# A change to a kernel

A Trainium2 kernel in raw Bass. Each change is traced through the code before it is run; then its result is given, and at the end why.

## The inputs

From the reference program:

~~~python
D_MODEL = 2048
BATCH = 1
SEQ = 256
DEPTH = 2
PLE_DIM = 256
D_A = D_MODEL // 2
A_GROUPS = 8
CONV_A_WIDTH = 31
D_B = D_MODEL // 2
RG_HEADS = 8
RG_HEAD_DIM = D_B // RG_HEADS
CONV_B_WIDTH = 4
RG_C = 8.0
SB_HEADS = 16
SB_HEAD_DIM = D_MODEL // SB_HEADS
BLOCK_Q = 128
D_FF = 4 * D_MODEL
N_EVEN = (DEPTH + 1) // 2
N_ODD = DEPTH // 2
EPS = 1e-6
D_IN_REC = 2 * D_A + 2 * D_B
kernel_name = "hybrid_conformer_rglru_stickbreaking_trunk"
_drawn_inputs = setup_inputs
def setup_inputs(seed: int = 0) -> dict:
    key = jax.random.key(seed)
    ks = jax.random.split(key, 32)
    f32 = jnp.float32
    nrm = lambda k, shape, fan_in: jax.random.normal(k, shape, f32) * (fan_in ** -0.5)
    gain = lambda k, shape: 1.0 + 0.05 * jax.random.normal(k, shape, f32)
    small = lambda k, shape: 0.02 * jax.random.normal(k, shape, f32)
    a_c = jax.random.uniform(ks[16], (N_EVEN, D_B), f32, 0.9, 0.999)
    a0 = a_c ** (1.0 / RG_C)
    rg_lambda = jnp.log(a0) - jnp.log1p(-a0)
    return {
        "x": jax.random.normal(ks[0], (BATCH, SEQ, D_MODEL), f32),
        "p": jax.random.normal(ks[1], (DEPTH, BATCH, SEQ, PLE_DIM), f32),
        "norm_mix_g": gain(ks[2], (DEPTH, D_MODEL)),
        "norm_mlp_g": gain(ks[3], (DEPTH, D_MODEL)),
        "norm_ple_g": gain(ks[4], (DEPTH, D_MODEL)),
        "norm_f_g": gain(ks[5], (D_MODEL,)),
        "w_in_rec": nrm(ks[6], (N_EVEN, D_MODEL, D_IN_REC), D_MODEL),
        "conv_a_w": nrm(ks[7], (N_EVEN, CONV_A_WIDTH, D_A), CONV_A_WIDTH),
        "conv_a_b": small(ks[8], (N_EVEN, D_A)),
        "ln_a_g": gain(ks[9], (N_EVEN, D_A)),
        "ln_a_b": small(ks[10], (N_EVEN, D_A)),
        "conv_b_w": nrm(ks[11], (N_EVEN, CONV_B_WIDTH, D_B), CONV_B_WIDTH),
        "conv_b_b": small(ks[12], (N_EVEN, D_B)),
        "w_rg_a": nrm(ks[13], (N_EVEN, RG_HEADS, RG_HEAD_DIM, RG_HEAD_DIM), RG_HEAD_DIM),
        "b_rg_a": small(ks[14], (N_EVEN, D_B)),
        "w_rg_x": nrm(ks[15], (N_EVEN, RG_HEADS, RG_HEAD_DIM, RG_HEAD_DIM), RG_HEAD_DIM),
        "b_rg_x": small(ks[17], (N_EVEN, D_B)),
        "rg_lambda": rg_lambda,
        "w_out_rec": nrm(ks[18], (N_EVEN, D_A + D_B, D_MODEL), D_A + D_B),
        "w_qkv": nrm(ks[19], (N_ODD, D_MODEL, 3 * D_MODEL), D_MODEL),
        "w_o_attn": nrm(ks[20], (N_ODD, D_MODEL, D_MODEL), D_MODEL),
        "w_mlp_up": nrm(ks[21], (DEPTH, D_MODEL, D_FF), D_MODEL),
        "w_mlp_down": nrm(ks[22], (DEPTH, D_FF, D_MODEL), D_FF),
        "w_ple_proj": nrm(ks[23], (DEPTH, PLE_DIM, D_MODEL), PLE_DIM),
        "w_ple_gate": nrm(ks[24], (DEPTH, D_MODEL, D_MODEL), D_MODEL),
    }
def setup_inputs(seed=0):
    import zlib
    import numpy as np
    out = dict(_drawn_inputs(seed))
    spreads = {}
    factors = {'norm_ple_g': 7.326, 'conv_a_b': 3.157, 'ln_a_b': 6.832, 'b_rg_a': 52.824, 'b_rg_x': 29.04}
    for name, (base, spread) in spreads.items():
        noise = np.random.default_rng([zlib.crc32(name.encode()), seed]).standard_normal(out[name].shape)
        drawn = base * np.exp(spread * noise) if base else spread * noise
        out[name] = __import__('jax').numpy.asarray(drawn.astype(out[name].dtype))
    for name, factor in factors.items():
        out[name] = (out[name] * factor).astype(out[name].dtype)
    return out
~~~

## The kernel

This version passes the check below. Parts that the changes do not touch are left out, as marked.

~~~python
from contextlib import ExitStack
import concourse.bass as bass
from concourse import mybir
P = 128
D = 2048
T = 256
FF = 4 * D
PLE = 256
DA = D // 2
DB = D // 2
CA = 31
CB = 4
DH = 128
NT = D // P
NG = D // T
CHUNK = 1024
NRAW = 4
NSPL = 8
EPS = 1e-6
PAD_A = CA - 1
PAD_B = CB - 1
XRP = PAD_B + T + 1
ALU = mybir.AluOpType
ACT = mybir.ActivationFunctionType
# ... lines 25 to 32 stand in the diff
G_OUTA, C_OUTA = 32, 87
G_MLP0, C_MLP0 = 40, 103
G_GATE0, C_GATE0 = 104, 359
G_QKV, C_QKV = 112, 391
G_PLE1, C_PLE1 = 136, 487
G_OUT1, C_OUT1 = 144, 492
G_MLP1, C_MLP1 = 152, 524
G_GATE1, C_GATE1 = 216, 780
# ... lines 41 to 48 stand in the diff
CONV_A_B = CONV_A_W + 8 * CA
LN_G = CONV_A_B + 8
LN_B = LN_G + 8
CONV_B_W = LN_B + 8
CONV_B_B = CONV_B_W + 8 * CB
RG_BA = CONV_B_B + 8
RG_BX = RG_BA + 8
LAMBDA = RG_BX + 8
NPAR = LAMBDA + 8
def trunk(nc, xT, pT, par, w_in, w_rg_a, w_rg_x, w_out, w_qkv, w_o, w_up, w_down, w_proj, w_gate, outT):
    with ExitStack() as ctx:
        def sb(name, shape, dt=F32):
            return ctx.enter_context(nc.sbuf_tensor(name, shape, dt))
        def sem(name):
            return ctx.enter_context(nc.semaphore(name))
        raw = sb("raw", [P, NRAW, 4, 256])
        spl = sb("spl", [P, NSPL, 4, 2, 256], F32R)
        h = sb("h", [P, NT, T])
        cross = sb("cross", [P, 2, T])
        tv = sb("tv", [P, 2, T])
        nacc = sb("nacc", [P, T])
# ... lines 70 to 76 left out
        onesA = sb("onesA", [P, P])
        epsb = sb("epsb", [P, 1])
# ... lines 79 to 81 left out
        XA = sb("XA", [P, NT, 2, T], F32R)
        with nc.sbuf_tensor("glu", [P, 8, PAD_A + T], F32) as glu, \
                nc.sbuf_tensor("xrp", [P, 2, XRP], F32) as xrp, \
                nc.sbuf_tensor("rest", [P, 8 * 2 * T - 8 * (PAD_A + T) - 2 * XRP], F32), \
                nc.sbuf_tensor("rg", [P, 8, 2, T], F32) as rg:
            pass
        XB = sb("XB", [P, NT, 2, T], F32R)
        with nc.sbuf_tensor("qk0", [P, 2, 2, 2, T], F32R) as qk0, nc.sbuf_tensor("v0", [P, 2, 2, T], F32R) as v0, \
# ... lines 90 to 95 stand in the diff
                nc.sbuf_tensor("dg", [P, NDG, P], F32) as dg, nc.sbuf_tensor("ident", [P, P], F32) as ident:
            pass
        qk1 = sb("qk1", [P, 2, 2, 2, T], F32R)
# ... lines 99 to 102 left out
        ps = ctx.enter_context(nc.psum_tensor("ps", [P, 4, 512], F32))
        Z = ctx.enter_context(nc.psum_tensor("Z", [P, 2, 512], F32))
        O = ctx.enter_context(nc.psum_tensor("O", [P, 2, 512], F32))
        raw_landed = [sem(f"raw_landed{i}") for i in range(NRAW)]
        hi_ready = sem("hi_ready")
        lo_ready = sem("lo_ready")
        chunk_used = sem("chunk_used")
# ... lines 110 to 113 left out
        sum_ready = sem("sum_ready")
# ... lines 115 to 120 left out
        stat_ready = sem("stat_ready")
# ... lines 122 to 133 left out
        glu_ready = sem("glu_ready")
        conv_step = sem("conv_step")
        dg_ready = sem("dg_ready")
        dg_used = sem("dg_used")
        conv_taken = sem("conv_taken")
        xr_step = sem("xr_step")
        xr_hi = sem("xr_hi")
        xr_tiles = sem("xr_tiles")
        gr_scaled = sem("gr_scaled")
        gr_ready = sem("gr_ready")
        rg_done = sem("rg_done")
        rg_cross = sem("rg_cross")
        rg_sum = sem("rg_sum")
        rg_act = sem("rg_act")
        rg_vec = sem("rg_vec")
        ln_part = sem("ln_part")
        ln_stat = sem("ln_stat")
        ln_act = sem("ln_act")
        ln_vec = sem("ln_vec")
# ... lines 153 to 176 left out
        yb_tiles = sem("yb_tiles")
        ya_tiles = sem("ya_tiles")
# ... lines 179 to 183 left out
        def bcast(ap, n):
            return ap.unsqueeze(1).broadcast_to([P, n, ap.shape[-1]])
        def par_col(c):
            return params[:, bass.ds(c, 1)]
# ... lines 188 to 191 left out
        def _(sp):
# ... lines 193 to 196 left out
            def load_group(m, it, w, col, row0=0, rows=(0, 4, 8, 12)):
                for j, r in enumerate(rows):
                    src = w[bass.ds(row0 + r * P, 4 * P), bass.ds(col, 256)]
                    load(m + j, it, src.rearrange("(t p) n -> p t n", p=P))
# ... lines 201 to 221 left out
            for k in range(4):
                sp.dma_start(h[:, 4 * k:4 * k + 4, :], xT[4 * k * P:(4 * k + 4) * P, :].rearrange(
                    "(t p) n -> p t n", p=P)).then_inc(x_landed[k], 16)
                if k == 0:
                    sp.dma_start(params[:, :], par).then_inc(par_landed, 16)
# ... lines 227 to 240 stand in the diff
            half_square(C_OUTB, w_out[0], DA)
            load_ple(C_PLE0, 0)
            half_square(C_OUTA, w_out[0], 0)
# ... lines 244 to 259 left out
        def _(pool):
# ... lines 261 to 271 left out
            pool.affine_select(out=ident[:, :], in_=y2[:, 0:P], compare_op=ALU.is_equal, fill=0.0, base=0,
                               pattern=[[-1, P]], channel_multiplier=1)
            pool.affine_select(out=mask[:, :], in_=tl[:, 1, 0:P], compare_op=ALU.is_gt, fill=0.0, base=0,
# ... lines 275 to 281 stand in the diff
                n_ = len(rows)
                for j in range(n_):
                    if mid is not None and j == n_ // 2:
                        mid()
                    if tiles is not None:
                        pe.wait_ge(*tiles[j])
                    pe.wait_ge(lo_ready, it * 8 + (m + j + 1))
                    w = spl[:, (m + j) % NSPL, :, :, :]
                    for q in range(4):
                        kt = rows[j] + q
                        first, last = j == 0 and q == 0, j == n_ - 1 and q == 3
                        for o in range(2):
                            c = slice(o * P, (o + 1) * P)
                            if tokens_out:
                                pe.matmul(ps[:, b + o, :], x[:, kt, 0, c], w[:, q, :, :], start=first, stop=False)
                                mm = pe.matmul(ps[:, b + o, 0:256], x[:, kt, 1, c], w[:, q, 0, :],
                                               start=False, stop=last)
                            else:
# ... lines 300 to 306 stand in the diff
                    pe.wait_ge(rstd_ready, n)
                mm = pe.matmul(Z[:, 0, 0:256], onesD[:, :], nacc[:, :], start=True, stop=True)
                if columns:
                    for t in range(2):
                        mm = pe.matmul(Z[:, 0, 256 + t:257 + t], nacc[:, t * P:(t + 1) * P], onesD[:, 0:1],
                                       start=False, stop=True, skip_group_check=True)
                mm.then_inc(stat_ready, 1)
            def after_res(f):
                return [(res_tiles, f + 2 * j + 2) for j in range(4)]
# ... lines 316 to 390 left out
            def after_norm(g, m, x, f_in, norm):
                first_pair(g, m, x, f_in, norm)
                with pe.Fori(1, 4) as i:
# ... lines 394 to 452 stand in the diff
                g, m = G_QKV + 3 * s, C_QKV + 12 * s
                gemm(g, i * 6, m, i * 3, XB, after_res(24) if first else None)
                if first:
                    stats(3, columns=True)
                gemm(g + 1, i * 6, m + 4, i * 3, XB, mid=None if first else lambda: suffix_sums(s - 1, i))
                gemm(g + 2, i * 6, m + 8, i * 3, XB, tokens_out=True,
                     mid=None if first else lambda: values(s - 1, i, (s - 1) % 2))
# ... lines 460 to 474 left out
        def _(act):
            def copy(out, in_, scale=1.0):
                return act.activation(out, in_, ACT.Copy, scale=scale)
            def split(m, it=0):
                if m < CHUNKS:
                    act.wait_ge(raw_landed[m % NRAW], it * (16 * 8 // NRAW) + 16 * (m // NRAW + 1))
                    if counts(m - NSPL + 1, it):
                        act.wait_ge(chunk_used, it * 8 + (m - NSPL + 1))
                    copy(spl[:, m % NSPL, :, 0, :], raw[:, m % NRAW, :, :]).then_inc(hi_ready, 1)
# ... lines 484 to 489 stand in the diff
                act.wait_ge(*ready)
                b = 2 * (g % 2)
                copy(cross[:, :, :], ps[:, b:b + 2, 256:512]).then_inc(cross_copied, 1)
            def group_done(m, it):
                return chunk_used, it * 8 + (m + 4)
            def norm(n, columns=False):
                act.wait_ge(stat_ready, n + 1)
                r = act.activation(rB[:, :], Z[:, 0, 0:256], ACT.Sqrt, bias=epsb[:, :])
                if columns:
                    r = act.activation(rC[:, :], Z[:, 0, 256:258], ACT.Sqrt, bias=epsb[:, :])
                r.then_inc(root_ready, 1)
# ... lines 501 to 583 left out
            act.activation(small[:, 1, :], small[:, 0, :], ACT.Exp, scale=-1.0).then_inc(lam_exp, 1)
            for f in range(8):
                if f >= 1:
                    act.wait_ge(sq_folded, 2 * f)
# ... lines 588 to 626 stand in the diff
            def rg_tanh():
                for t in range(8):
                    r = act.activation(mlt[:, t, :], rg[:, t, 0, :], ACT.Tanh, scale=lamc[:, t:t + 1])
                r.then_inc(rg_act, 1)
# ... lines 631 to 638 stand in the diff
            rg_tanh()
            split(C_GLU + NSPL + 2)
            split(C_GLU + NSPL + 3)
            take_cross(G_GLU, 0, group_done(C_GLU, 0))
            act.wait_ge(rg_vec, 3)
            act.activation(mlt[:, :, :], mlt[:, :, :], ACT.Sqrt).then_inc(rg_act, 1)
            period(C_GLU + 4, 0)
            take_cross(G_GLU + 1, 0, group_done(C_GLU + 4, 0))
# ... lines 647 to 698 stand in the diff
                    period(m, i, 2)
                    take_cross(G_OUTA + s, i * 4, (chunk_used, i * 8 + (m + 2)))
                    residual(i * 4 + (H_OUTA + s), i * 8 + 2 * s, 1, XA)
            mlp(G_MLP0, C_MLP0, 0, H_MLP0, 1, XB, 2, XA)
            gates(G_GATE0, C_GATE0, 0, H_GATE0, 2, 3, XB)
            def soft_exp(pr, i):
                act.wait_ge(z_ready, i * 2 + (pr + 1))
                act.activation(te[:, :, :], Z[:, :, 0:384], ACT.Abs).then_inc(z_abs, 1)
                act.wait_ge(z_abs, i * 2 + (pr + 1))
                act.activation(te[:, :, :], te[:, :, :], ACT.Exp, scale=-1.0).then_inc(z_exp, 1)
                act.wait_ge(z_exp, i * 2 + (pr + 1))
                act.activation(te[:, :, :], te[:, :, :], ACT.Ln, bias=1.0).then_inc(z_log, 1)
            def soft_round(pr, i):
                act.wait_ge(soft_ready, i * 2 + (pr + 1))
                copy(ws[:, :, 0, :], tl[:, :, :]).then_inc(soft_hi, 1)
            def weights_exp(pr, i):
                act.wait_ge(logw_cut, i * 2 + (pr + 1))
                act.activation(tl[:, :, :], te[:, :, :], ACT.Exp).then_inc(w_exp, 1)
            def weights_round(pr, i):
                act.wait_ge(w_ready, i * 2 + (pr + 1))
                copy(ws[:, :, 0, :], tl[:, :, :]).then_inc(w_hi, 1)
            def out_round(pr, i):
                act.wait_ge(o_ready, i * 2 + (pr + 1))
# ... lines 722 to 728 stand in the diff
                        steps[q](s - 1, i)
                    split(m + NSPL + q, i * 3)
                take_cross(g, i * 6, group_done(m, i * 3))
# ... lines 732 to 735 left out
                copy(out, tv[:, :, :]).then_inc(qk_hi, 1)
# ... lines 737 to 758 left out
        def _(dve):
            def split(m, it=0):
                if m < CHUNKS:
                    dve.wait_ge(hi_ready, it * 8 + (m + 1))
# ... lines 763 to 768 stand in the diff
            def lo_of(X, t0, n, v):
                return dve.tensor_tensor(X[:, bass.ds(t0, n), 1, :], v, X[:, bass.ds(t0, n), 0, :].bitcast(F32),
                                         ALU.subtract)
            def take_sum(g, gi, out=None):
                b = 2 * (g % 2)
                dve.wait_ge(cross_copied, gi + (g + 1))
                dve.tensor_tensor(tv[:, :, :] if out is None else out, cross[:, :, :], ps[:, b:b + 2, 0:256],
                                  ALU.add).then_inc(sum_ready, 1)
            def scaled(g, gi, out, done):
                dve.wait_ge(sum_ready, gi + (g + 1))
                dve.tensor_tensor(out, tv[:, :, :], bcast(rB[:, :], 2), ALU.mult).then_inc(done, 1)
            def norm(n, columns=False):
                dve.wait_ge(root_ready, n + 1)
                r = dve.reciprocal(rB[:, :], rB[:, :])
                if columns:
                    r = dve.reciprocal(rC[:, :], rC[:, :])
                r.then_inc(rstd_ready, 1)
                dve.wait_ge(rstd_ready, n + 1)
# ... lines 787 to 914 left out
            def short_conv(c):
                for n in range(2 * CB):
# ... lines 917 to 920 left out
                    o = pp[:, bass.ds(t, 1), :]
                    if k == 0:
                        r = dve.tensor_scalar(o, x, w, par_col(t + CONV_B_B), ALU.mult, ALU.add)
# ... lines 924 to 951 stand in the diff
                dve.wait_ge(glu_val, c + 1)
            def glu_gate(c):
                take_sum(G_GLU + 1, c * 2)
                scaled(G_GLU + 1, c * 2, tv[:, :, :], glu_scaled)
                dve.wait_ge(glu_sig, c + 1)
                gl = glu[:, bass.ds(c * 2, 2), PAD_A:]
                dve.tensor_tensor(gl, gl, tv[:, :, :], ALU.mult).then_inc(glu_ready, 1)
                dve.wait_ge(glu_ready, c + 1)
# ... lines 960 to 978 stand in the diff
            for t in range(8):
                r = dve.tensor_tensor_scan(rg[:, t, 0, :], dec[:, t, :], rg[:, t, 1, :], 0.0, ALU.mult, ALU.add)
            r.then_inc(rg_vec, 1)
            split(C_GLU + 4 + NSPL + 2)
            dve.wait_ge(rg_vec, 5)
# ... lines 984 to 1045 stand in the diff
                    period(C_OUTA + 2 * s, i, 2)
                    take_sum(G_OUTA + s, i * 4)
                    dve.wait_ge(sum_ready, i * 4 + (G_OUTA + s + 1))
# ... lines 1049 to 1053 left out
            def keep_earlier_keys(done):
                d = tl[:, :, :].rearrange("p e (b n) -> p e b n", n=P)[:, :, 0:3:2, :]
                dve.tensor_tensor(d, d, mask[:, :].unsqueeze(1).unsqueeze(1).broadcast_to([P, 2, 2, P]),
                                  ALU.mult).then_inc(done, 1)
            def soft_sum(pr, i):
# ... lines 1059 to 1063 left out
            def soft_rest(pr, i):
# ... lines 1065 to 1067 left out
            def weights_cut(pr, i):
                dve.wait_ge(logw_ready, i * 2 + (pr + 1))
                dve.tensor_scalar(te[:, :, :], z, 0.0, None, ALU.min).then_inc(logw_cut, 1)
            def weights_mask(pr, i):
                dve.wait_ge(w_exp, i * 2 + (pr + 1))
                keep_earlier_keys(w_ready)
            def weights_rest(pr, i):
                dve.wait_ge(w_hi, i * 2 + (pr + 1))
                dve.tensor_tensor(ws[:, :, 1, :], tl[:, :, :], ws[:, :, 0, :].bitcast(F32),
                                  ALU.subtract).then_inc(w_split, 1)
            def out_rest(pr, i):
                dve.wait_ge(o_hi, i * 2 + (pr + 1))
# ... lines 1080 to 1086 stand in the diff
                        steps[q](s - 1, i)
                    split(m + NSPL + q, i * 3)
                take_sum(g, i * 6)
                if first and part == 0:
                    norm(3, columns=True)
                dve.wait_ge(sum_ready, i * 6 + (g + 1))
                if part == 0:
                    dve.scalar_tensor_tensor(out=tv[:, :, :], in0=tv[:, :, :], scalar=float(DH) ** -0.5,
                                             in1=bcast(rB[:, :], 2), op0=ALU.mult, op1=ALU.mult).then_inc(qk_scaled, 1)
                elif part == 1:
                    dve.tensor_tensor(tv[:, :, :], tv[:, :, :], bcast(rB[:, :], 2), ALU.mult).then_inc(qk_scaled, 1)
# ... lines 1098 to 1102 left out
                X = vv[s] if part == 2 else qk[s][:, part, :, :, :]
# ... lines 1104 to 1158 left out
~~~

## The check

Each version is built for the chip and then run in the instruction-level simulator with its race detector on. The run must end, and the outputs must be finite and agree with the reference within bounds. A version can fail by a data race, a semaphore race, a deadlock, NaN or inf, wrong values, a read of memory that it has not written, or a refusal by the build. The simulator fills memory that was never written with NaN and refuses most reads of bytes that still belong to an earlier tile.

## Change 1, to the kernel above

~~~diff
--- before.py
+++ after.py
@@ -25,8 +25,8 @@
 F32 = mybir.dt.float32
 F32R = mybir.dt.float32r
 AX_X = mybir.AxisListType.X
-G_REC, C_REC = 0, 0
-C_RG = 32
+G_REC, C_REC = 0, 2
+C_RG = 8
 G_GLU, C_GLU = 8, 34
 G_OUTB, C_OUTB = 16, 66
 G_PLE0, C_PLE0 = 24, 82
@@ -41,8 +41,8 @@
 CHUNKS = 812
 H_OUTB, H_OUTA, H_MLP0, H_GATE0, H_OUT1, H_MLP1, H_GATE1 = 0, 8, 16, 48, 56, 64, 96
 NDG = 14
-CSTEPS = CA + 1
-PRE, PER_HALF = 3, 14
+CA_PE = 24
+CSTEPS = 39
 LAM_STEPS = 17
 GAIN = 0
 CONV_A_W = GAIN + 7 * NT
@@ -90,6 +90,8 @@
                 nc.sbuf_tensor("te", [P, 2, 384], F32) as te:
             pass
         pp = sb("pp", [P, NT, T])
+        with nc.sbuf_tensor("wrg", [P, 2, 4, 2, 256], F32R) as wrg:
+            pass
         with nc.sbuf_tensor("mlt", [P, 8, T], F32) as mlt, nc.sbuf_tensor("dec", [P, 8, T], F32) as dec:
             pass
         with nc.sbuf_tensor("y", [P, 8, T], F32) as y, nc.sbuf_tensor("y2", [P, T], F32) as y2, \
@@ -227,14 +229,14 @@
                 src = w_in[0, k * 4 * P:(k + 1) * 4 * P, 2 * DA:2 * DA + 256]
                 load(k, 0, src.rearrange("(t p) n -> p t n", p=P))
             load_group(4, 0, w_in[0], 2 * DA + DB)
-            with sp.Fori(1, 4) as i:
-                load_group(C_REC, i, w_in[0], i * 256 + 2 * DA)
-                load_group(C_REC + 4, i, w_in[0], i * 256 + 2 * DA + DB)
             for j, w in enumerate((w_rg_a, w_rg_x)):
                 m = C_RG + j
                 sp.wait_ge(lo_ready, m - NRAW + 1)
                 dst = raw[:, m % NRAW, :, :].rearrange("p a (b n) -> p (a b) n", b=2)
                 sp.dma_start(dst, w[0].rearrange("h i j -> i h j")).then_inc(raw_landed[m % NRAW], 16)
+            with sp.Fori(1, 4) as i:
+                load_group(C_REC, i, w_in[0], i * 256 + 2 * DA)
+                load_group(C_REC + 4, i, w_in[0], i * 256 + 2 * DA + DB)
             with sp.Fori(0, 4) as i:
                 load_group(C_GLU, i, w_in[0], i * 256)
                 load_group(C_GLU + 4, i, w_in[0], i * 256 + DA)
@@ -275,7 +277,7 @@
                                pattern=[[1, P]], channel_multiplier=-1).then_inc(consts_ready, 1)
         @block.tensor
         def _(pe):
-            def gemm(g, gi, m, it, x, tiles=None, rows=(0, 4, 8, 12), tokens_out=False, mid=None):
+            def gemm(g, gi, m, it, x, tiles=None, rows=(0, 4, 8, 12), tokens_out=False, mid=None, releases=1):
                 b = 2 * (g % 2)
                 if counts(g - 1, gi):
                     pe.wait_ge(sum_ready, gi + (g - 1))
@@ -300,7 +302,7 @@
                                 pe.matmul(ps[:, b + o, :], w[:, q, 0, c], x[:, kt, :, :], start=first, stop=False)
                                 mm = pe.matmul(ps[:, b + o, 0:256], w[:, q, 1, c], x[:, kt, 0, :],
                                                start=False, stop=last)
-                    mm.then_inc(chunk_used, 1)
+                    mm.then_inc(chunk_used, releases if j == n_ - 1 else 1)
             def stats(n, columns=False):
                 pe.wait_ge(sq_folded, 16 * (n + 1))
                 if n > 0:
@@ -394,59 +396,57 @@
                     for s in range(2):
                         gemm(g + s, i * 2, m + 4 * s, i, x)
             pe.wait_ge(consts_ready, 1)
-            gemm(G_REC, 0, C_REC, 0, XA, after_res(0))
-            gemm(G_REC + 1, 0, C_REC + 4, 0, XA, mid=lambda: stats(0))
-            with pe.Fori(1, 4) as i:
+            gemm(G_REC, 0, 0, 0, XA, after_res(0))
+            gemm(G_REC + 1, 0, 4, 0, XA, mid=lambda: stats(0), releases=3)
+            def rg_head(pair, j):
+                B = (Z, O)[j]
+                if j == 0:
+                    pe.wait_ge(xr_tiles, pair + 1)
+                if pair > 0:
+                    pe.wait_ge(rg_sum, 2 * pair + j - 1)
+                for a in range(2):
+                    x, w = XB[:, 8 + 2 * pair + j, :, :], wrg[:, a, pair, :, j * P:(j + 1) * P]
+                    pe.matmul(B[:, a, :], w[:, 0, :], x, start=True, stop=False)
+                    mm = pe.matmul(B[:, a, 0:256], w[:, 1, :], x[:, 0, :], start=False, stop=True)
+                mm.then_inc(rg_done, 1)
+            pe.wait_ge(lo_ready, C_RG + 2)
+            for i in range(1, 4):
                 for s in range(2):
-                    gemm(G_REC + s, i * 2, C_REC + 4 * s, i, XA)
-            pe.wait_ge(lo_ready, C_RG + 2)
-            for t in range(8):
-                B = (Z, O)[t % 2]
-                if t % 2 == 0:
-                    pe.wait_ge(xr_tiles, t // 2 + 1)
-                if t >= 2:
-                    pe.wait_ge(rg_sum, t - 1)
-                for a in range(2):
-                    w = spl[:, (C_RG + a) % NSPL, t // 2, :, (t % 2) * P:(t % 2 + 1) * P]
-                    pe.matmul(B[:, a, :], w[:, 0, :], XB[:, 8 + t, :, :], start=True, stop=False)
-                    mm = pe.matmul(B[:, a, 0:256], w[:, 1, :], XB[:, 8 + t, 0, :], start=False, stop=True)
-                if t < 7:
-                    mm.then_inc(rg_done, 1)
-                else:
-                    mm.then_inc(chunk_used, 2)
-            def conv(pair, count, tap, slots, first=False):
-                if first:
+                    gemm(G_REC + 2 * i + s, 0, C_REC + 8 * i + 4 * s, 0, XA)
+                    rg_head(i - 1, s)
+            rg_head(3, 0)
+            rg_head(3, 1)
+            def conv(pair, count, tap, n):
+                if tap == 0:
                     pe.wait_ge(glu_ready, pair + 1)
-                for k, slot in enumerate(slots):
+                for k in range(tap, tap + n):
                     pe.wait_ge(dg_ready, count + (k + 1))
-                    pe.matmul(O[:, 0, 0:256], dg[:, slot, :], glu[:, bass.ds(pair * 2 + 1, 1), bass.ds(tap + k, T)],
-                              start=first and k == 0, stop=False, skip_group_check=True).then_inc(dg_used, 1)
+                    pe.matmul(O[:, 0, 0:256], dg[:, k % NDG, :], glu[:, bass.ds(pair * 2 + 1, 1), k:k + T],
+                              start=(k == 0), stop=(k == CA_PE - 1), skip_group_check=True).then_inc(dg_used, 1)
             gemm(G_GLU, 0, C_GLU, 0, XA)
             pe.wait_ge(rg_sum, 8)
             gemm(G_GLU + 1, 0, C_GLU + 4, 0, XA)
             with pe.Fori(1, 4) as c:
-                def taps(tap, n):
-                    conv(c - 1, c * CA + (tap - CA), tap, [k % NDG for k in range(tap, tap + n)], tap == 0)
-                gemm(G_GLU, c * 2, C_GLU, c, XA, mid=lambda: taps(0, 8))
-                taps(8, 8)
-                gemm(G_GLU + 1, c * 2, C_GLU + 4, c, XA, mid=lambda: taps(16, 8))
-                taps(24, 7)
-            done = 3 * CA
-            def out_half(g, m, rows, tiles, taps=None):
-                with pe.Fori(0, 2) as i:
-                    for s in range(4):
-                        gemm(g + s, i * 4, m + 2 * s, i, XB, tiles, rows)
-                        if taps is not None:
-                            a, b = taps[s], taps[s + 1]
-                            conv(3, i * PER_HALF + (done + PRE + a), i * PER_HALF + (PRE + a),
-                                 [k % 7 for k in range(a, b)])
-            conv(3, done, 0, range(7, 7 + PRE), True)
-            out_half(G_OUTB, C_OUTB, (8, 12), [(yb_tiles, 1)] * 2, (0, 4, 7, 11, 14))
+                for s in range(2):
+                    def taps(tap):
+                        conv(c - 1, c * CA_PE - CA_PE, tap, 6)
+                    gemm(G_GLU + s, c * 2, C_GLU + 4 * s, c, XA, mid=lambda: taps(12 * s))
+                    taps(12 * s + 6)
+            def ln_mean(n):
+                pe.wait_ge(ln_part, n)
+                pe.matmul(Z[:, 0, 0:256], onesA[:, :], nacc[:, :], start=True, stop=True).then_inc(ln_stat, 1)
+            for s in range(NG):
+                gemm(G_OUTB + s, 0, C_OUTB + 2 * s, 0, XB, [(yb_tiles, 1)] * 2, (8, 12))
+                if s < 4:
+                    conv(3, 3 * CA_PE, 6 * s, 6)
+                if s == 4:
+                    ln_mean(1)
+                if s == 6:
+                    ln_mean(2)
             ple(G_PLE0, C_PLE0, 0, range(8))
-            for n in range(2):
-                pe.wait_ge(ln_part, n + 1)
-                pe.matmul(Z[:, 0, 0:256], onesA[:, :], nacc[:, :], start=True, stop=True).then_inc(ln_stat, 1)
-            out_half(G_OUTA, C_OUTA, (0, 4), [(ya_tiles, 1)] * 2)
+            with pe.Fori(0, 2) as i:
+                for s in range(4):
+                    gemm(G_OUTA + s, i * 4, C_OUTA + 2 * s, i, XB, [(ya_tiles, 1), (ya_tiles, 2)], (0, 4))
             mlp(G_MLP0, C_MLP0, XA, XB, 8, 1, 0)
             after_norm(G_GATE0, C_GATE0, XA, 16, 2)
             def pair(s, i, first):
@@ -484,6 +484,10 @@
             def period(m, it, k=4):
                 for q in range(k):
                     split(m + NSPL + q, it)
+            def split_rg(j):
+                m = C_RG + j
+                act.wait_ge(raw_landed[m % NRAW], 16 * (m // NRAW + 1))
+                copy(wrg[:, j, :, 0, :], raw[:, m % NRAW, :, :]).then_inc(hi_ready, 1)
             def take_cross(g, gi, ready):
                 if counts(g, gi):
                     act.wait_ge(sum_ready, gi + g)
@@ -588,39 +592,55 @@
                 squares(2 * f)
                 if f % 2 == 1:
                     split(4 + f // 2)
-            def rec_pair(c, first):
-                period(C_REC, c)
-                take_cross(G_REC, c * 2, group_done(C_REC, c))
-                if first:
-                    norm(0)
+            def round_x(c):
                 act.wait_ge(xr_step, c * 9 + 9)
                 copy(XB[:, bass.ds(c * 2 + 8, 2), 0, :], pp[:, bass.ds(c * 2, 2), :]).then_inc(xr_hi, 1)
-                period(C_REC + 4, c)
-                take_cross(G_REC + 1, c * 2, group_done(C_REC + 4, c))
+            def gelu_gate(c):
                 act.wait_ge(gr_scaled, c + 1)
                 act.activation(pp[:, bass.ds(c * 2 + 8, 2), :], tv[:, :, :], ACT.Gelu_apprx_tanh).then_inc(gr_ready, 1)
-            rec_pair(0, True)
-            with act.Fori(1, 4) as c:
-                rec_pair(c, False)
-            for t in range(8):
-                B = (Z, O)[t % 2]
-                if t < 7:
-                    act.wait_ge(rg_done, t + 1)
-                else:
-                    act.wait_ge(chunk_used, C_RG + 2)
-                if t == 0:
-                    act.wait_ge(sum_ready, G_GLU)
-                else:
-                    act.wait_ge(rg_sum, t)
-                copy(cross[:, :, :], B[:, :, 256:512]).then_inc(rg_cross, 1)
-            period(C_RG, 0, 2)
-            act.wait_ge(rg_sum, 8)
-            def rg_sigmoid(a, bias):
-                for t in range(8):
-                    r = act.activation(rg[:, t, a, :], rg[:, t, a, :], ACT.Sigmoid, bias=par_col(bias + t))
+            def head_cross(pair, j, sums):
+                act.wait_ge(rg_done, pair * 2 + (j + 1))
+                act.wait_ge(*sums)
+                copy(cross[:, :, :], (Z, O)[j][:, :, 256:512]).then_inc(rg_cross, 1)
+            def head_sigmoids(pair):
+                act.wait_ge(rg_sum, pair * 2 + 2)
+                for j in range(2):
+                    for a, bias in enumerate((RG_BA, RG_BX)):
+                        o = rg[:, bass.ds(pair * 2 + j, 1), a, :]
+                        r = act.activation(o, o, ACT.Sigmoid, bias=par_col(pair * 2 + (bias + j)))
                 r.then_inc(rg_act, 1)
+            def rec_pair(c):
+                period(C_REC, c)
+                if not isinstance(c, int):
+                    act.wait_ge(rg_sum, c * 2 - 2)
+                take_cross(G_REC, c * 2, group_done(C_REC, c))
+                round_x(c)
+                head_cross(c - 1, 0, (sum_ready, c * 2 + 1))
+                period(C_REC + 4, c)
+                act.wait_ge(rg_sum, c * 2 - 1)
+                take_cross(G_REC + 1, c * 2, group_done(C_REC + 4, c))
+                gelu_gate(c)
+                head_cross(c - 1, 1, (sum_ready, c * 2 + 2))
+                head_sigmoids(c - 1)
+            for j in range(2):
+                split_rg(j)
+            for m in (10, 11):
+                split(m)
+            take_cross(G_REC, 0, (chunk_used, 4))
+            norm(0)
+            round_x(0)
+            for m in range(12, 18):
+                split(m)
+            take_cross(G_REC + 1, 0, (chunk_used, 8))
+            gelu_gate(0)
+            rec_pair(1)
+            with act.Fori(2, 4) as c:
+                rec_pair(c)
+            head_cross(3, 0, (rg_sum, 6))
+            head_cross(3, 1, (rg_sum, 7))
+            head_sigmoids(3)
             def rg_exp():
-                act.wait_ge(rg_act, 1)
+                act.wait_ge(rg_act, 4)
                 act.wait_ge(lam_chain, LAM_STEPS)
                 for t in range(8):
                     act.activation(dec[:, t, :], rg[:, t, 0, :], ACT.Exp, scale=nlamc[:, t:t + 1])
@@ -631,8 +651,6 @@
             def glu_gate(c):
                 act.wait_ge(glu_scaled, c + 1)
                 act.activation(tv[:, :, :], tv[:, :, :], ACT.Sigmoid).then_inc(glu_sig, 1)
-            rg_sigmoid(0, RG_BA)
-            rg_sigmoid(1, RG_BX)
             split(C_GLU + NSPL)
             rg_exp()
             split(C_GLU + NSPL + 1)
@@ -647,52 +665,50 @@
             glu_gate(0)
             act.wait_ge(rg_vec, 6)
             copy(XB[:, 8:16, 0, :], pp[:, 0:8, :]).then_inc(rg_act, 1)
-            def tap_matrices(pair, count, tap, n, slot):
-                for k in range(n):
-                    if tap + k >= NDG:
+            def tap_matrices(pair, count, tap, n):
+                if tap == 0 and (not isinstance(pair, int) or pair > 0):
+                    act.wait_ge(dg_used, count)
+                for k in range(tap, tap + n):
+                    if k >= NDG:
                         act.wait_ge(dg_used, count + (k + 1 - NDG))
-                    act.activation(dg[:, (slot + k) % NDG, :], ident[:, :], ACT.Copy,
-                                   scale=par_col((pair * 2 + 1) * CA + (tap + CONV_A_W + k))).then_inc(dg_ready, 1)
-            def take_conv(pair):
-                act.wait_ge(dg_used, pair * CA + CA)
-                act.activation(y[:, bass.ds(pair * 2 + 1, 1), :], O[:, 0:1, 0:256], ACT.Identity,
-                               bias=par_col(pair * 2 + (1 + CONV_A_B))).then_inc(conv_taken, 1)
-            with act.Fori(1, 4) as c:
-                for g, m, tap in ((G_GLU, C_GLU, 0), (G_GLU + 1, C_GLU + 4, 16)):
-                    for q in range(4):
-                        a, b = tap + 4 * q, min(tap + 4 * q + 4, CA)
-                        tap_matrices(c - 1, c * CA + (a - CA), a, b - a, a)
-                        split(m + NSPL + q, c)
-                    take_cross(g, c * 2, group_done(m, c))
+                    act.activation(dg[:, k % NDG, :], ident[:, :], ACT.Copy,
+                                   scale=par_col((pair * 2 + 1) * CA + (CONV_A_W + k))).then_inc(dg_ready, 1)
+            def glu_pair(c):
+                for q in range(8):
+                    tap_matrices(c - 1, c * CA_PE - CA_PE, 3 * q, 3)
+                    split(C_GLU + NSPL + q, c)
+                    if q % 4 == 3:
+                        take_cross(G_GLU + q // 4, c * 2, group_done(C_GLU + q - 3, c))
                 glu_gate(c)
-                take_conv(c - 1)
-            done = 3 * CA
-            tap_matrices(3, done, 0, PRE, 7)
-            with act.Fori(0, 2) as i:
-                for s, (a, b) in enumerate(((0, 4), (4, 7), (7, 11), (11, 14))):
-                    for k in range(a, b):
-                        act.wait_ge(dg_used, i * PER_HALF + (done + PRE + k - 6))
-                        act.activation(dg[:, k % 7, :], ident[:, :], ACT.Copy,
-                                       scale=par_col(i * PER_HALF + (7 * CA + CONV_A_W + PRE + k))
-                                       ).then_inc(dg_ready, 1)
-                    period(C_OUTB + 2 * s, i, 2)
-                    take_cross(G_OUTB + s, i * 4, (chunk_used, i * 8 + (C_OUTB + 2 * s + 2)))
-            take_conv(3)
+            glu_pair(1)
+            with act.Fori(2, 4) as c:
+                glu_pair(c)
             def ple_cross(g, m, layer, units):
                 for u in units:
                     take_cross(g + u, 0, (ple_done, 7 * layer + u + 1) if u < 7 else (chunk_used, m + 5))
-            ple_cross(G_PLE0, C_PLE0, 0, range(8))
+            for s in range(NG):
+                if s < 4:
+                    tap_matrices(3, 3 * CA_PE, 6 * s, 6)
+                period(C_OUTB + 2 * s, 0, 2)
+                take_cross(G_OUTB + s, 0, (chunk_used, C_OUTB + 2 * s + 2))
+                if s == 5:
+                    act.wait_ge(ln_vec, 1)
+                    act.activation(dec[:, :, :], y[:, :, :], ACT.Square).then_inc(ln_act, 1)
+            act.wait_ge(ln_stat, 2)
+            act.activation(nacc[:, :], Z[:, 0, 0:256], ACT.Sqrt, bias=epsb[:, :]).then_inc(ln_act, 1)
+            ple_cross(G_PLE0, C_PLE0, 0, range(3))
+            for k in range(2):
+                act.wait_ge(ln_vec, 3 + k)
+                for t in range(4 * k, 4 * k + 4):
+                    r = act.activation(y[:, t, :], y[:, t, :], ACT.Silu, scale=par_col(LN_G + t), bias=par_col(LN_B + t))
+                    if t == 4 * k + 1:
+                        ple_cross(G_PLE0, C_PLE0, 0, (3 + 2 * k,))
+                r.then_inc(ln_act, 1)
+                act.wait_ge(ln_act, 3 + 2 * k)
+                copy(XB[:, 4 * k:4 * k + 4, 0, :], y[:, 4 * k:4 * k + 4, :]).then_inc(ln_act, 1)
+                ple_cross(G_PLE0, C_PLE0, 0, (4 + 2 * k,))
+            ple_cross(G_PLE0, C_PLE0, 0, (7,))
             period(C_PLE0, 0, 5)
-            act.wait_ge(ln_vec, 1)
-            act.activation(dec[:, :, :], y[:, :, :], ACT.Square).then_inc(ln_act, 1)
-            act.wait_ge(ln_stat, 2)
-            act.activation(tv[:, 0, :], Z[:, 0, 0:256], ACT.Sqrt, bias=epsb[:, :]).then_inc(ln_act, 1)
-            act.wait_ge(ln_vec, 3)
-            for t in range(8):
-                r = act.activation(y[:, t, :], y[:, t, :], ACT.Silu, scale=par_col(LN_G + t), bias=par_col(LN_B + t))
-            r.then_inc(ln_act, 1)
-            act.wait_ge(ln_act, 3)
-            copy(XB[:, 0:8, 0, :], y[:, :, :]).then_inc(ln_act, 1)
             with act.Fori(0, 2) as i:
                 for s in range(4):
                     m = C_OUTA + 2 * s
@@ -722,7 +738,7 @@
                 copy(XA[:, bass.ds(i * 4 + 2 * pr, 2), 0, :], O[:, :, 0:256]).then_inc(o_hi, 1)
             def qkv(part, s, i, first=False):
                 g, m = G_QKV + 3 * s + part, C_QKV + 12 * s + 4 * part
-                steps = ((None, soft_exp, soft_round, None), (None, None, weights_exp, weights_round),
+                steps = ((soft_exp, soft_round, None, None), (None, None, weights_exp, weights_round),
                          (None, None, None, out_round))[part]
                 for q in range(4):
                     if steps[q] is not None and not first:
@@ -763,6 +779,12 @@
                     s = spl[:, m % NSPL, :, :, :]
                     dve.tensor_tensor(s[:, :, 1, :], raw[:, m % NRAW, :, :], s[:, :, 0, :].bitcast(F32),
                                       ALU.subtract).then_inc(lo_ready, 1)
+            def split_rg(j):
+                m = C_RG + j
+                dve.wait_ge(hi_ready, m + 1)
+                s = wrg[:, j, :, :, :]
+                dve.tensor_tensor(s[:, :, 1, :], raw[:, m % NRAW, :, :], s[:, :, 0, :].bitcast(F32),
+                                  ALU.subtract).then_inc(lo_ready, 1)
             def period(m, it, k=4):
                 for q in range(k):
                     split(m + NSPL + q, it)
@@ -924,28 +946,41 @@
                     else:
                         r = dve.scalar_tensor_tensor(out=o, in0=x, scalar=w, in1=o, op0=ALU.mult, op1=ALU.add)
                     r.then_inc(xr_step, 1)
-            def rec_pair(c, first):
-                period(C_REC, c)
-                if not first:
-                    dve.wait_ge(gr_ready, c)
+            def x_value(c):
                 take_sum(G_REC, c * 2)
-                if first:
+                if isinstance(c, int) and c == 0:
                     norm(0)
                 scaled(G_REC, c * 2, xrp[:, :, PAD_B:PAD_B + T], xr_step)
                 short_conv(c)
                 dve.wait_ge(xr_hi, c + 1)
                 lo_of(XB, c * 2 + 8, 2, pp[:, bass.ds(c * 2, 2), :]).then_inc(xr_tiles, 1)
-                period(C_REC + 4, c)
+            def gate_value(c):
                 take_sum(G_REC + 1, c * 2)
                 scaled(G_REC + 1, c * 2, tv[:, :, :], gr_scaled)
-            rec_pair(0, True)
+            def head_sum(pair, j):
+                dve.wait_ge(rg_cross, pair * 2 + (j + 1))
+                dve.tensor_tensor(rg[:, bass.ds(pair * 2 + j, 1), :, :], cross[:, :, :].unsqueeze(1),
+                                  (Z, O)[j][:, :, 0:256].unsqueeze(1), ALU.add).then_inc(rg_sum, 1)
+            def rec_pair(c):
+                period(C_REC, c)
+                dve.wait_ge(gr_ready, c)
+                x_value(c)
+                head_sum(c - 1, 0)
+                period(C_REC + 4, c)
+                gate_value(c)
+                head_sum(c - 1, 1)
+            for j in range(2):
+                split_rg(j)
+            for m in (10, 11):
+                split(m)
+            x_value(0)
+            for m in range(12, 18):
+                split(m)
+            gate_value(0)
             with dve.Fori(1, 4) as c:
-                rec_pair(c, False)
-            for t in range(8):
-                B = (Z, O)[t % 2]
-                dve.wait_ge(rg_cross, t + 1)
-                dve.tensor_tensor(rg[:, t, :, :], cross[:, :, :], B[:, :, 0:256], ALU.add).then_inc(rg_sum, 1)
-            period(C_RG, 0, 2)
+                rec_pair(c)
+            head_sum(3, 0)
+            head_sum(3, 1)
             def glu_value(c):
                 take_sum(G_GLU, c * 2)
                 scaled(G_GLU, c * 2, glu[:, bass.ds(c * 2, 2), PAD_A:], glu_val)
@@ -960,19 +995,19 @@
             r_, i_ = rg[:, :, 0, :], rg[:, :, 1, :]
             dve.wait_ge(gr_ready, 4)
             split(C_GLU + NSPL)
-            dve.wait_ge(rg_act, 2)
+            dve.wait_ge(rg_act, 4)
             dve.tensor_tensor(i_, i_, pp[:, 0:8, :], ALU.mult).then_inc(rg_vec, 1)
             split(C_GLU + NSPL + 1)
             split(C_GLU + NSPL + 2)
-            dve.wait_ge(rg_act, 3)
+            dve.wait_ge(rg_act, 5)
             dve.tensor_tensor(r_, dec[:, :, :], dec[:, :, :], ALU.mult).then_inc(rg_vec, 1)
+            split(C_GLU + NSPL + 3)
             dve.wait_ge(rg_vec, 2)
             dve.scalar_tensor_tensor(out=mlt[:, :, :], in0=r_, scalar=1.0, in1=mlt[:, :, :],
                                      op0=ALU.add, op1=ALU.mult).then_inc(rg_vec, 1)
-            split(C_GLU + NSPL + 3)
             glu_value(0)
             split(C_GLU + 4 + NSPL)
-            dve.wait_ge(rg_act, 4)
+            dve.wait_ge(rg_act, 6)
             dve.tensor_tensor(i_, i_, mlt[:, :, :], ALU.mult).then_inc(rg_vec, 1)
             split(C_GLU + 4 + NSPL + 1)
             dve.wait_ge(rg_vec, 4)
@@ -984,62 +1019,88 @@
             dve.tensor_tensor(pp[:, 0:8, :], r_, pp[:, 8:16, :], ALU.mult).then_inc(rg_vec, 1)
             split(C_GLU + 4 + NSPL + 3)
             glu_gate(0)
-            dve.wait_ge(rg_act, 5)
+            dve.wait_ge(rg_act, 7)
             lo_of(XB, 8, 8, pp[:, 0:8, :]).then_inc(yb_tiles, 1)
-            def conv(pair, base, n0, n1):
-                yt, y2t = y[:, bass.ds(pair * 2, 1), :], y2[:, :].unsqueeze(1)
-                for n in range(n0, n1):
+            def conv(pair, base, q):
+                first, y2t, second = y[:, bass.ds(pair * 2, 1), :], y2[:, :].unsqueeze(1), y[:, bass.ds(pair * 2 + 1, 1), :]
+                def step(n):
+                    return n + n // 4
+                if q == 0:
+                    dve.wait_ge(glu_ready, pair + 1)
+                for n in range(4 * q, 4 * q + 4):
+                    o = (first, y2t)[n % 2]
+                    if n < CA:
+                        x, w = glu[:, bass.ds(pair * 2, 1), n:n + T], par_col(pair * (2 * CA) + (CONV_A_W + n))
+                    if n >= 2:
+                        dve.wait_ge(conv_step, base + step(n - 2 if n < CA else n - 1) + 1)
                     if n == 0:
-                        dve.wait_ge(glu_ready, pair + 1)
-                    if n >= 2:
-                        dve.wait_ge(conv_step, base + (n - 1 if n < CA else n))
-                    if n == CA:
-                        r = dve.tensor_tensor(yt, yt, y2t, ALU.add)
+                        r = dve.tensor_scalar(o, x, w, par_col(pair * 2 + CONV_A_B), ALU.mult, ALU.add)
+                    elif n == 1:
+                        r = dve.tensor_scalar(o, x, w, None, ALU.mult)
+                    elif n < CA:
+                        r = dve.scalar_tensor_tensor(out=o, in0=x, scalar=w, in1=o, op0=ALU.mult, op1=ALU.add)
                     else:
-                        x = glu[:, bass.ds(pair * 2, 1), n:n + T]
-                        w = par_col(pair * (2 * CA) + (CONV_A_W + n))
-                        if n == 0:
-                            r = dve.tensor_scalar(yt, x, w, par_col(pair * 2 + CONV_A_B), ALU.mult, ALU.add)
-                        elif n == 1:
-                            r = dve.tensor_scalar(y2t, x, w, None, ALU.mult)
-                        else:
-                            o = (yt, y2t)[n % 2]
-                            r = dve.scalar_tensor_tensor(out=o, in0=x, scalar=w, in1=o, op0=ALU.mult, op1=ALU.add)
+                        r = dve.tensor_tensor(first, first, y2t, ALU.add)
                     r.then_inc(conv_step, 1)
-                    if n == CA:
-                        dve.wait_ge(conv_step, base + CSTEPS)
+                if q < 7:
+                    k = CA_PE + q
+                    x, w = glu[:, bass.ds(pair * 2 + 1, 1), k:k + T], par_col(pair * (2 * CA) + (CONV_A_W + CA + k))
+                    if q == 0:
+                        r = dve.tensor_scalar(second, x, w, par_col(pair * 2 + (1 + CONV_A_B)), ALU.mult, ALU.add)
+                    else:
+                        dve.wait_ge(conv_step, base + 5 * q)
+                        r = dve.scalar_tensor_tensor(out=second, in0=x, scalar=w, in1=second, op0=ALU.mult, op1=ALU.add)
+                    r.then_inc(conv_step, 1)
+                else:
+                    dve.wait_ge(conv_step, base + CSTEPS)
+            def conv_end(pair):
+                dve.wait_ge(dg_used, pair * CA_PE + CA_PE)
+                second = y[:, bass.ds(pair * 2 + 1, 1), :]
+                dve.tensor_tensor(second, second, O[:, 0:1, 0:256], ALU.add).then_inc(conv_taken, 1)
             with dve.Fori(1, 4) as c:
                 for q in range(8):
-                    conv(c - 1, c * CSTEPS - CSTEPS, 4 * q, 4 * q + 4)
+                    conv(c - 1, c * CSTEPS - CSTEPS, q)
                     split(C_GLU + NSPL + q, c)
                     if q == 3:
                         glu_value(c)
                 glu_gate(c)
-            for s in range(8):
+                conv_end(c - 1)
+            def ple_sums(g, units):
+                for u in units:
+                    take_sum(g + u, 0, pp[:, 2 * u:2 * u + 2, :])
+            for s in range(NG):
                 for q in range(2):
-                    conv(3, 3 * CSTEPS, 4 * s + 2 * q, 4 * s + 2 * q + 2)
+                    if s < 4:
+                        conv(3, 3 * CSTEPS, 2 * s + q)
                     split(C_OUTB + 2 * s + q + NSPL)
                 take_sum(G_OUTB + s, 0)
                 dve.wait_ge(sum_ready, G_OUTB + s + 1)
                 add_h(H_OUTB + s, 2 * s, first=True)
-            dve.wait_ge(conv_taken, 4)
-            dve.wait_ge(stat_ready, 1)
-            dve.tensor_reduce(nacc[:, :], y[:, :, :].rearrange("p t n -> p n t"), AX_X, ALU.add).then_inc(ln_part, 1)
-            def ple_sums(g, units):
-                for u in units:
-                    take_sum(g + u, 0, pp[:, 2 * u:2 * u + 2, :])
-            ple_sums(G_PLE0, range(8))
+                if s == 3:
+                    conv_end(3)
+                    dve.wait_ge(conv_taken, 4)
+                    dve.tensor_reduce(nacc[:, :], y[:, :, :].rearrange("p t n -> p n t"), AX_X,
+                                      ALU.add).then_inc(ln_part, 1)
+                elif s == 4:
+                    dve.wait_ge(ln_stat, 1)
+                    dve.tensor_tensor(y[:, :, :], y[:, :, :], bcast(Z[:, 0, 0:256], 8), ALU.subtract).then_inc(ln_vec, 1)
+                elif s == 5:
+                    dve.wait_ge(ln_act, 1)
+                    dve.tensor_reduce(nacc[:, :], dec[:, :, :].rearrange("p t n -> p n t"), AX_X,
+                                      ALU.add).then_inc(ln_part, 1)
+            dve.wait_ge(ln_act, 2)
+            dve.reciprocal(nacc[:, :], nacc[:, :]).then_inc(ln_vec, 1)
+            dve.wait_ge(ln_vec, 2)
+            for k in range(2):
+                yk = y[:, 4 * k:4 * k + 4, :]
+                dve.tensor_tensor(yk, yk, bcast(nacc[:, :], 4), ALU.mult).then_inc(ln_vec, 1)
+            ple_sums(G_PLE0, range(4))
+            for k in range(2):
+                dve.wait_ge(ln_act, 4 + 2 * k)
+                lo_of(XB, 4 * k, 4, y[:, 4 * k:4 * k + 4, :]).then_inc(ya_tiles, 1)
+                ple_sums(G_PLE0, (4 + 2 * k, 5 + 2 * k))
             period(C_PLE0, 0, 5)
-            dve.wait_ge(ln_stat, 1)
-            dve.tensor_tensor(y[:, :, :], y[:, :, :], bcast(Z[:, 0, 0:256], 8), ALU.subtract).then_inc(ln_vec, 1)
-            dve.wait_ge(ln_act, 1)
-            dve.tensor_reduce(nacc[:, :], dec[:, :, :].rearrange("p t n -> p n t"), AX_X, ALU.add).then_inc(ln_part, 1)
-            dve.wait_ge(ln_act, 2)
-            dve.reciprocal(tv[:, 0, :], tv[:, 0, :]).then_inc(ln_vec, 1)
-            dve.wait_ge(ln_vec, 2)
-            dve.tensor_tensor(y[:, :, :], y[:, :, :], bcast(tv[:, 0, :], 8), ALU.mult).then_inc(ln_vec, 1)
-            dve.wait_ge(ln_act, 4)
-            lo_of(XB, 0, 8, y[:, :, :]).then_inc(ya_tiles, 1)
+            dve.wait_ge(ln_vec, 4)
             clear(1)
             with dve.Fori(0, 2) as i:
                 for s in range(4):
@@ -1080,7 +1141,7 @@
                 lo_of(XA, i * 4 + 2 * pr, 2, O[:, :, 0:256]).then_inc(att_tiles, 1)
             def qkv(part, s, i, first=False):
                 g, m = G_QKV + 3 * s + part, C_QKV + 12 * s + 4 * part
-                steps = ((None, None, soft_sum, soft_rest), (None, None, weights_cut, weights_mask),
+                steps = ((soft_sum, soft_rest, None, None), (None, None, weights_cut, weights_mask),
                          (weights_rest, None, None, out_rest))[part]
                 for q in range(4):
                     if steps[q] is not None and not first:
~~~

### Trace

1. The diff, in order.
- Constants: `C_REC` 0→2, `C_RG` 32→8, `CA_PE = 24`, `CSTEPS` 32→39; `PRE` and `PER_HALF` are removed.
- SBUF: `wrg` is a temporary after `pp`, sharing bytes with `mlt`/`dec` and with `y`/`y2`/`dg`.
- Sync: the two gate-weight loads move ahead of the recurrent loop.
- PE: `gemm` gets `releases`; `rg_head` (Z, O, `rg_done`) is interleaved with the gemms; `conv` now does 24 taps into `O[:, 0, 0:256]`; layer-norm matmuls move into the OUTB loop; OUTA waits for two values of `ya_tiles`.
- ACT: adds `split_rg`, `head_cross`, `head_sigmoids`, a new `rec_pair` and tap matrices 3 at a time; `take_conv` is deleted; layer-norm work moves; `soft_exp`/`soft_round` move one split earlier.
- DVE: adds `split_rg`, `head_sum`, new `rg_act` values, a conv with 39 steps and `conv_end`; layer norm is spread over OUTB; soft steps move earlier.

2. Chunk numbering. The first pair uses chunks 0..7, gates 8 and 9, then `C_REC + 8*i + 4*s` gives 10..17, 18..25, 26..33, and `C_GLU = 34` follows. Chunk 10 sits in raw slot 2 and waits for 16*(10//4+1) = 48, from loads 2, 6 and 10. Its spl slot 2 needs `chunk_used` ≥ 3. Chunk 16 needs 9 and chunk 17 needs 10. The gemm over 4..7 ends with `releases=3`, moving 7 to 10, so both are served. `group_done(C_GLU, 0)` is 38 = 10 + 24 + 4. The numbers agree.

3. Do the gate weights stay intact? `wrg` is 2*4*2*256*4 B = 16 KiB, exactly `mlt` + `dec`. `rg_tanh` writes `mlt` after `head_sigmoids(3)` has waited for `rg_sum` 8, so all eight heads have been read by then. `raw` viewed as (a b) gives head 2a+b at columns b*128, matching `wrg[:, a, pair, :, j * P:(j + 1) * P]`.

4. Who used these bytes before? Pool reads `y2[:, 0:P]` for `ident`, and `y2` appears to lie where `wrg[:, 1, 0, 0, :]` lies. The old first chunk after 7 waited for `chunk_used`, hence for PE behind `consts_ready`. `split_rg(1)` waits only for `raw_landed`. An ACT wait on the constants could stand in the left-out lines 501 to 583. This stays open and is not guessed at.

5. Heads. Pair 0 writes Z after `xr_tiles` 1. That follows `round_x(0)`, which follows ACT `norm(0)` reading Z. Pair 1 j=0 waits `rg_sum` 1, j=1 waits 2; pair 3 waits 6 and 7. Those are the previous reads of the same bank pair.
`cross` at c=1: head_cross(0,0) waits `sum_ready` 3, the next take_cross waits `rg_sum` 1, and head_cross(0,1) waits `sum_ready` 4. At c=2, take_cross waits `rg_sum` 2. Each overwrite has its reader behind it.

6. `rg` lies over `XB[:, 8:16]`. `head_sum` writes tile 2*pair+j only after `rg_done` and `rg_cross` for that head, while `round_x(c)` writes tiles 8+2c and up. They are disjoint. `rg_act` counts four sigmoid increments, tanh 5, sqrt 6, copy 7, and DVE waits for 4, 5, 6, 7. These match.

7. Tap matrices and progress, c=1. ACT at q=0,1 makes taps 0..5; split q=1 needs chunk j=1, used before `mid` at j=2. At q=4, k=14 waits `dg_used` ≥ 1; at q=7, k=23 waits ≥ 10, with 12 already used. No cycle appears. At the next pair, `tap == 0` waits `dg_used` ≥ count, so `dg` slots are free.

8. DVE conv steps. Per q there are four first-channel steps and one second-channel step, except at q=7: 7*5+4 = 39 = `CSTEPS`. For n=4 the wait is step(2)+1 = 3; n=5 waits step(3)+1 = 4. The second channel waits 5*q, its own previous step. n=31 waits step(30)+1 = 38. Correct.

9. Who protects O between pairs? The old reader was ACT `take_conv`, which stood ahead of the next pair's tap matrices on the same strict FIFO, so `dg_ready` carried the order to PE. The new reader is DVE:
`dve.tensor_tensor(second, second, O[:, 0:1, 0:256], ALU.add).then_inc(conv_taken, 1)`.
It comes after `glu_gate(c)`. Trip c=1: `glu_gate(1)` raises `glu_ready` to 2, then `conv_end(0)` waits `dg_used` ≥ 24 and reads O.
PE in trip c=2 runs `conv(1, 24, 0, 6)`. It waits `glu_ready` ≥ 2, already true before `conv_end(0)`, and `dg_ready` ≥ 25. Then it writes `O[:, 0, 0:256]` with start=True.

10. Does another wait close this? `dg_ready` 25 comes from ACT `tap_matrices(1, 24, 0, 3)`, which waits `dg_used` ≥ 24, a PE count. ACT before it did `glu_gate(1)`, waiting `glu_scaled`, which DVE raises before `glu_ready`. The trip-2 gemm needs `lo_ready` ≥ 16+34+2 = 52 before `mid`, i.e. chunks up to 51. DVE split those at q=0,1 of trip 1 (`C_GLU + 8 + q + 8`, chunks 50 and 51). `sum_ready` ≥ 4+7 = 11 is `glu_value(1)`, done at q=3. All precede `conv_end(0)`. `conv_taken` is waited only by DVE (≥ 4) in the printed lines, and the whole new `conv` is printed. Nothing orders the overwrite after the read.

11. The same gap recurs. Trip 2 leaves `conv_end(1)` against conv pair 2. After trip 3, `conv_end(2)` faces `conv(3, 72, 0, 6)` in the first OUTB gemm. `yb_tiles` is old, and `glu_ready` 4 again comes before the read. The PSUM page also warns that TensorE writing and VectorE reading one bank and quadrant together is a collision, and that the chip does not arbitrate it.

12. Remaining places. `conv_end(3)` precedes the ln reduce through `conv_taken` 4. `ln_mean(1)` waits `ln_part` 1, and ACT Square waits `ln_vec` 1. `nacc` is overwritten by the second reduce after `ln_stat` 1, and by Sqrt after `ln_stat` 2. `ya_tiles` reaches 2 after both halves. The earlier `soft_exp`/`soft_sum` keep their semaphore waits.

13. Forecast. The numbering and the overlay of `rg` hold. The unordered pair on O bank 0, the DVE read in `conv_end(c - 1)` against the PE start matmul of the next pair, is certain from printed lines. The `wrg`/`y2` doubt would be of the same kind and earlier. A data race is expected first.

Verdict before the run: it fails with a data race (chance of passing: 7 in 100).

### Result

The version failed with a data race.

~~~text
PsumBankConflict: PSUM bank conflict (core 0): PE WRITE(O) and the earlier DVE READ(O) both use PSUM bank 6, partitions 0-31, and nothing orders them: the earlier instruction is DVE instruction #235 and engine PE is only synchronized with DVE instructions through #234.
Prior Instruction I-11334 : DVE TensorTensor wait:S[dg_used]>=R[DVE_tmp_11331] out=[dt.float32@y_set:R[DVE_tmp_10711][[2048, 128], [1, 256]]] in=[dt.float32@y_set:R[DVE_tmp_10711][[2048, 128], [1, 256]], dt.float32@O_set:[[1024, 128], [1, 256]]] op=AluOpType.add  update:S[conv_taken]++1
Current Instruction I-2023 :  PE Matmult out=[dt.float32@O_set:[[1024, 128], [1, 256]]] in=[dt.float32@glu_set:R[PE_tmp_2021][[2288, 128], [1, 256]], dt.float32@dg_set:[[1792, 128], [1, 128]]] start_tensor_calc=True stop_tensor_calc=False tile_size=(128, 128) tile_position=(0, 0)  update:S[dg_used]++1
~~~

## Trying a fix

Step 9 found it: DVE #235 is `conv_end`, PE holds DVE only through #234, and the matmul restarts O in bank 6. PE needs an order after that read. Raising `glu_ready` after `conv_end(c - 1)` supplies it, also for step 11's recurrences, and adds no wait.

~~~diff
--- before.py
+++ after.py
@@ -1064,6 +1064,6 @@
                     if q == 3:
                         glu_value(c)
+                conv_end(c - 1)
                 glu_gate(c)
-                conv_end(c - 1)
             def ple_sums(g, units):
                 for u in units:
~~~

PE's existing wait for `glu_ready` ≥ pair + 1 now counts an increment behind `conv_end(pair - 1)`, for pairs 1, 2 and 3. No cycle appears: `conv_end` needs the trip's 24 taps, whose gemms, splits and tap matrices need nothing from `glu_gate(c)`. The `wrg`/`y2` doubt did not stop the run before this point. The layer-norm moves and earlier soft steps rest partly on left-out lines, so a hidden second fault is the main risk. Chance of passing: 82 in 100.

The patched version passed the check.

The run confirms the cause and the reordering; the patched version was not run on a chip. The patch cures the fault: `conv(1, ...)`, `conv(2, ...)` and `conv(3, ...)` now wait for an increment issued after the previous read of O. It gives up an overlap, since the second gemm's sum and the gate in `glu_gate(c)` now stand behind all 24 taps. Another place is a PE wait at tap 0 for `conv_taken` ≥ pair.

## Why change 1 failed

The PSUM page gives the deciding rule: two engines that use one bank and quadrant must be ordered. By that page the chip does not arbitrate. An overlap raises `PSUM_COLLISION` and mostly spoils the read, and an early start matmul would also overwrite the sum, so the result on a chip can be wrong too.

Before the change, ACT's queue order put `take_conv` ahead of the next `tap_matrices`, so `dg_ready` covered the read.

The trace in hindsight. The forecast was right. Steps 9 and 10 decided it, and their counts recount correctly (52, 11, 25, 24).

Step 5 is false in "pair 3 waits 6 and 7": PE waits for `rg_sum` ≥ `2 * pair + j - 1`, which is 5 and 6; 6 and 7 are ACT's waits in `head_cross(3, ...)`. The conclusion holds.

Step 11 is false in "in the first OUTB gemm": `conv(3, 3 * CA_PE, 6 * s, 6)` follows that gemm. The race there holds in the failing version, since that gemm's waits (`sum_ready` 15, `lo_ready` 68) also come before `conv_end(2)`.

Step 4 rested on left-out lines. The patched version keeps `wrg` over `y2`, so its pass settles that doubt for the checker only.

To carry over. When the read that frees a PSUM accumulator moves to another engine, check that the next start matmul is still ordered after that read. A wait that counts the read's own increment, or that of a later compute instruction of the new engine, does it, directly or through a chain of waits. A wait that covered the read only through the old reader's place in its queue no longer covers it by that path.
